# A change to a kernel

A Trainium2 kernel in Tile. Each change is traced through the code before it is run; then its result is given, and at the end why.

## The inputs

From the reference program:

~~~python
D_MODEL = 2048
BATCH = 1
SEQ = 256
DEPTH = 1
MIX_WIDTH = D_MODEL
GROUP_WIDTH = MIX_WIDTH // 4
RET_HEADS = 4
RET_DK = GROUP_WIDTH // (2 * RET_HEADS)
RET_DV = 2 * RET_DK
RET_CHUNK = 128
SSD_INNER = GROUP_WIDTH
SSD_HEADDIM = 64
SSD_HEADS = SSD_INNER // SSD_HEADDIM
SSD_GROUPS = 2
SSD_STATE = 128
SSD_CONV = 4
SSD_CHUNK = 128
SSD_CONV_DIM = SSD_INNER + 2 * SSD_GROUPS * SSD_STATE
DT_MIN = 1e-3
DT_MAX = 1e-1
DIFF_HEADS = 4
DIFF_HD = GROUP_WIDTH // (2 * DIFF_HEADS)
DIFF_QBLOCK = 128
DIL_HEADS = 8
DIL_HD = GROUP_WIDTH // DIL_HEADS
DIL_PATTERNS = ((128, 1), (512, 4), (2048, 16))
FFN_HIDDEN = -(-8 * D_MODEL // (3 * 256)) * 256
IN_COLS = sum(IN_SPLITS)
NORM_EPS = 1e-6
kernel_name = 'hybrid_parallel_head_group_block'
_first_inputs = setup_inputs
_narrow_inputs = setup_inputs
~~~

The reference program's inputs, by name, type and shape:

~~~text
x: float32 [1, 256, 2048]
norm_mix_pre: float32 [1, 2048]
w_in: float32 [1, 2048, 6152]
ret_norm: float32 [1, 512]
ssd_conv_w: float32 [1, 1024, 4]
ssd_conv_b: float32 [1, 1024]
ssd_dt_bias: float32 [1, 8]
ssd_a_log: float32 [1, 8]
ssd_d: float32 [1, 8]
ssd_norm: float32 [1, 512]
diff_lambda: float32 [1, 4, 64]
diff_norm: float32 [1, 128]
w_out: float32 [1, 2048, 2048]
norm_mix_post: float32 [1, 2048]
norm_ffn_pre: float32 [1, 2048]
w_gate: float32 [1, 2048, 5632]
w_up: float32 [1, 2048, 5632]
w_down: float32 [1, 5632, 2048]
norm_ffn_post: float32 [1, 2048]
~~~

## The kernel

This version passes the check below. Parts that the changes do not touch are left out, as marked.

~~~python
from contextlib import ExitStack
import numpy as np
import concourse.bass as bass
import concourse.tile as tile
from concourse import mybir
from concourse.masks import make_identity
from concourse._compat import with_exitstack
F32 = mybir.dt.float32
F32R = mybir.dt.float32r
AF = mybir.ActivationFunctionType
ALU = mybir.AluOpType
AX = mybir.AxisListType
P = 128
S = 256
D = 2048
KT = D // P
FF = 5632
EPS = 1e-6
NEG = -1e30
LAM_INIT = 0.2
W_IN_BLOCKS = [
    ("lv", 5640, 512), ("lq", 4616, 512), ("lk", 5128, 512),
    ("dq", 3080, 512), ("dk", 3592, 512), ("dv", 4104, 512),
    ("sx0", 2048, 384), ("sx1", 2432, 384), ("sx2", 2816, 264), ("sz", 1536, 512),
    ("rqk", 0, 512), ("rv", 512, 512), ("rg", 1024, 512),
]
WARM = 9
CK = 2
FFB = FF // 512
FKT = FF // P
S_UNITS = (0, 2, 4)
S_DOWN = ((0, 1, 5, 8), (0, 1, 3, 5, 7, 8, 10))
X_STEPS = [(0, 1), (1, 2), (2, 4), (4, 6), (6, 8), (8, 10), (10, 12), (12, 14), (14, 16)]
def _pieces(cols, n_kt):
    off, out = 0, []
    for n in cols:
        row = []
        for c in range(n_kt // CK):
            row.append((off, n))
            off += P * CK * n
        out.append(row)
    return out, off
def _pack(w, blocks, n_kt):
    parts = []
    for c0, n in blocks:
        b = w[:, c0:c0 + n].reshape(n_kt // CK, CK, P, n).transpose(0, 2, 1, 3)
        parts.append(np.ascontiguousarray(b).reshape(-1))
    return np.concatenate(parts)
def _pack4(wa, wb, blocks, n_kt):
    parts = []
    for (ca, cb, n) in blocks:
        a, b = (w[:, c:c + n].reshape(n_kt // 2, 2, P, n) for w, c in ((wa, ca), (wb, cb)))
        q = np.stack([a[:, 0], b[:, 1], b[:, 0], a[:, 1]], axis=2)
        parts.append(np.ascontiguousarray(q).reshape(-1))
    return np.concatenate(parts)
def _consts():
    p = np.arange(P, dtype=np.float64)
    h4 = np.arange(4, dtype=np.float64)
    gam = np.log1p(-np.exp2(-5.0 - h4))
    rel = np.arange(S, dtype=np.float64)[None, :] - p[:, None]
    ret = np.where(rel[:, None, :] >= 0, np.exp(gam[None, :, None] * np.maximum(rel, 0)[:, None, :]), 0.0) / 8.0
    dist = p[:, None] - np.arange(S, dtype=np.float64)[None, :] + P
    ok = dist >= 0
    s4 = np.exp2(-8.0 * (h4 + 1.0) / 4)
    dif = np.where(ok[:, None, :], -8.0 * s4[None, :, None] * dist[:, None, :], NEG)
    s8 = np.exp2(-8.0 * (np.arange(8, dtype=np.float64) + 1.0) / 8)
    cnt = ((dist <= 128).astype(np.float64) + (dist % 4 == 0) + (dist % 16 == 0)) * ok
    logc = np.where(cnt > 0, np.log(np.maximum(cnt, 1.0)), 0.0)
    dil = np.where((cnt > 0)[:, None, :], 8.0 * (logc[:, None, :] - s8[None, :, None] * dist[:, None, :]), NEG)
    tri = (p[:, None] <= p[None, :]).astype(np.float64)
    msk = np.concatenate([tri, np.ones((P, P)), tri, 1.0 - tri], axis=1)
    f = lambda a: np.ascontiguousarray(a.astype(np.float32).reshape(P, -1))
    return {"c_ret": f(ret), "c_dif": f(dif), "c_dil": f(dil), "c_msk": f(msk)}
@with_exitstack
def block_kernel(ctx: ExitStack, tc: tile.TileContext, I, out):
    nc = tc.nc
    big = ctx.enter_context(tc.tile_pool(name="big", bufs=34))
    wp = ctx.enter_context(tc.tile_pool(name="wp", bufs=4))
    t2p = ctx.enter_context(tc.tile_pool(name="t2p", bufs=4))
    cst = ctx.enter_context(tc.tile_pool(name="cst", bufs=1))
    sm = ctx.enter_context(tc.tile_pool(name="sm", bufs=2))
    ps_a = ctx.enter_context(tc.tile_pool(name="ps_a", bufs=4, space=bass.MemoryType.PSUM))
    ps_b = ctx.enter_context(tc.tile_pool(name="ps_b", bufs=2, space=bass.MemoryType.PSUM))
    ps_c = ctx.enter_context(tc.tile_pool(name="ps_c", bufs=2, space=bass.MemoryType.PSUM))
    dram = ctx.enter_context(tc.tile_pool(name="dram", bufs=1, space=bass.MemoryType.DRAM))
    count = {"b": 0, "t": 0}
    def T(shape, name, dt=F32):
        count["t"] += 1
        return big.tile(shape, dt, tag="t", name=f"{name}_{count['t']}")
    def T2(n, name):
        count["t"] += 1
        return t2p.tile([P, n], F32, tag="t2", name=f"{name}_{count['t']}")
    def mixps(name):
        count["b"] += 1
        pool = ps_b if count["b"] % 2 else ps_c
        return pool.tile([P, 512], F32, tag="b", name=f"{name}_{count['b']}")
    def accps(name):
        count["b"] += 1
        return ps_a.tile([P, 512], F32, tag="a", name=f"{name}_{count['b']}")
    ident = cst.tile([P, P], F32, name="ident")
    make_identity(nc, ident)
    mhalf = cst.tile([P, 8], F32, name="mhalf")
    nc.vector.memset(mhalf, -0.5)
    ones = cst.tile([P, P], F32, name="ones")
    nc.vector.memset(ones, 1.0)
    nc.scalar.activation(mhalf, mhalf, AF.Copy)
    wps = ps_c.tile([P, 512], F32, tag="b", name="warm_ps")
    for _ in range(WARM):
        nc.tensor.matmul(wps[:, :P], lhsT=ones, rhs=ones, start=True, stop=True)
    def late(ins):
        tc.keep_in_program_order(ins)
    def rsq(ss, n, k, name, rest=EPS):
        a = sm.tile([P, 8], F32, tag="rs_a", name=f"{name}_a")
        nc.gpsimd.tensor_scalar(a[:, :k], ss, 1.0 / n, rest, ALU.mult, ALU.add)
        r = cst.tile([P, 8], F32, name=f"{name}_r")
        nc.gpsimd.tensor_tensor(r[:, :k], a[:, :k], mhalf[:, :k], ALU.pow)
        return r
    def row_scale(ss, n, name):
        nc.vector.tensor_reduce(ss[:, 4:5], ss[:, 0:3], AX.X, ALU.add)
        nc.vector.tensor_scalar(ss[:, 4:5], ss[:, 4:5], 1.0 / n, EPS, ALU.mult, ALU.add)
        return rsq(ss[:, 3:4], n, 1, name, ss[:, 4:5])
    def bc(ap, n):
        return ap.unsqueeze(2).to_broadcast([ap.shape[0], ap.shape[1], n])
    def split_w(src, off, n, held=False, fine=False):
        raw = wp.tile([P, CK * 512], F32, tag="raw", bufs=5, name="raw")
        if held:
            hi, lo = (T([P, CK, 512], q, F32R) for q in ("hi", "lo"))
        else:
            hi, lo = (wp.tile([P, CK, 512], F32R, tag=q, name=q) for q in ("hi", "lo"))
        r3 = raw[:, :CK * n].rearrange("p (c n) -> p c n", c=CK)
        w3 = src[off:off + P * CK * n].rearrange("(p c n) -> p c n", p=P, c=CK)
        for k in [slice(k, k + 1) for k in range(CK)] if fine else [slice(0, CK)]:
            nc.sync.dma_start(r3[:, k, :], w3[:, k, :])
            nc.scalar.copy(hi[:, k, :n], r3[:, k, :])
            nc.vector.tensor_tensor(lo[:, k, :n], r3[:, k, :], hi[:, k, :n].bitcast(F32), ALU.subtract)
        return hi, lo
    def operand(name, n_kt):
        return [T([P, 2, 2, S], name, F32R) for _ in range(n_kt // 2)]
    def part(x, kt, i, cols=slice(0, S)):
        return x[kt // 2][:, kt % 2, i, cols]
    def mm3(acc, x, kt, half, ws, n, first, last):
        a, b = (part(x, kt, i, slice(half * P, (half + 1) * P)) for i in range(2))
        for d, (hi, lo) in zip(acc, ws):
            nc.tensor.matmul(d[:, :n], lhsT=a, rhs=hi[:, kt % CK, :n], start=first, stop=False)
            nc.tensor.matmul(d[:, :n], lhsT=a, rhs=lo[:, kt % CK, :n], start=False, stop=False)
        for d, (hi, lo) in zip(acc, ws):
            nc.tensor.matmul(d[:, :n], lhsT=b, rhs=hi[:, kt % CK, :n], start=False, stop=last)
    def gemm_T(x, src, row, n_kt, accs, group=1, between=None):
        for c0 in range(0, n_kt // CK, group):
            ws = []
            for c in range(c0, c0 + group):
                if between and c in between:
                    between[c]()
                ws.append(split_w(src, *row[c]))
            for j, d in enumerate(accs):
                cols = slice(j * P, (j + 1) * P)
                for k in range(group * CK):
                    kt = c0 * CK + k
                    hi, lo = ws[k // CK]
                    mms = [
                        (d, hi[:, k % CK, cols], x[kt // 2][:, kt % 2].rearrange("p a b -> p (a b)")),
                        (d[:, S:2 * S], lo[:, k % CK, cols], part(x, kt, 0)),
                    ]
                    if kt > 0:
                        mms.reverse()
                    for i, (o, l, r) in enumerate(mms):
                        nc.tensor.matmul(o, lhsT=l, rhs=r, start=kt == 0 and i == 0, stop=kt == n_kt - 1 and i == 1)
    def add_parts(dst, acc):
        nc.scalar.copy(dst, acc[:, :S])
        nc.vector.tensor_tensor(dst, dst, acc[:, S:2 * S], ALU.add)
    def gemm(x, srcs, rows, n, n_kt, accs, skew=0, held=(), between=None):
        n_c = n_kt // CK
        ws = {}
        def piece(c, half):
            if c not in ws:
                ws[c] = [split_w(src, *row[c], c in held) for src, row in zip(srcs, rows)]
            for k in range(CK):
                kt = c * CK + k
                mm3(accs[half], x, kt, half, ws[c], n, kt == 0, kt == n_kt - 1)
        for c in range(n_c + skew):
            if between and c in between:
                between[c]()
            if c < n_c:
                piece(c, 0)
            if c >= skew:
                piece(c - skew, 1)
    def split_T(ps, x, kt0, half):
        cols = slice(half * P, (half + 1) * P)
        for i in range(2):
            v = ps[:, i * 256:(i + 1) * 256].rearrange("p (a b) -> p a b", a=2)
            d1, d2 = (x[kt0 // 2 + i][:, :, q, cols] for q in range(2))
            nc.scalar.copy(d1, v)
            nc.vector.tensor_tensor(d2, v, d1.bitcast(F32), ALU.subtract)
    def spread(rs, name):
        ps = mixps(name)
        for h in range(2):
            d = t2p.tile([P, P], F32, tag="t2", name=f"{name}{h}")
            nc.vector.tensor_scalar(d, ident, rs[h][:, 0:1], None, ALU.mult)
            nc.tensor.matmul(ps[:, h * P:(h + 1) * P], lhsT=ones, rhs=d, start=True, stop=True)
        o = cst.tile([P, S], F32, tag="rs_bc", name=name)
        nc.vector.tensor_copy(o, ps[:, :S])
        return o
    def tr4(src, name, n=4):
        ps = mixps(name)
        for j in range(n):
            nc.tensor.transpose(ps[:, j * P:(j + 1) * P], src[:, j * P:(j + 1) * P], ident)
        return ps
    g_mix = cst.tile([P, KT], F32, name="g_mix")
    nc.scalar.dma_start(g_mix, I["g_mix"])
    xs = operand("xs", KT)
    def prep_x(k0, k1):
        n = k1 - k0
        raw = wp.tile([P, CK * 512], F32, tag="raw", bufs=5, name="rawx")
        nc.sync.dma_start(raw[:, :n * S], I["xT"][k0 * P * S:k1 * P * S].rearrange("(p f) -> p f", p=P))
        for k in range(n):
            kt = k0 + k
            v = raw[:, k * S:(k + 1) * S]
            a, b = part(xs, kt, 0), part(xs, kt, 1)
            nc.scalar.activation(a, v, AF.Copy, scale=g_mix[:, kt:kt + 1])
            nc.vector.scalar_tensor_tensor(b, v, g_mix[:, kt:kt + 1], a.bitcast(F32), ALU.mult, ALU.subtract)
    rs_x = []
    ss_x = [sm.tile([P, 3], F32, tag="ssx", name=f"ssx{h}") for h in range(2)]
    def x_stats(half, q):
        raw = wp.tile([P, CK * 512], F32, tag="raw", bufs=5, name="rawt")
        late(nc.sync.dma_start(raw, I["x"][half * P:(half + 1) * P, q * 1024:(q + 1) * 1024]))
        nc.scalar.activation(raw, raw, AF.Square, accum_out=ss_x[half][:, q:q + 1])
    def load_const(name, src, n):
        t = T([P, n], name)
        late(nc.sync.dma_start(t, src))
        return t
    w_rows, _ = _pieces([n for _, _, n in W_IN_BLOCKS], KT)
    col = {name: i for i, (name, _, _) in enumerate(W_IN_BLOCKS)}
    def project(name, between=None):
        i = col[name]
        n = W_IN_BLOCKS[i][2]
        accs = [[accps(f"{name}{h}")] for h in range(2)]
        gemm(xs, [I["w_in"]], [w_rows[i]], n, KT, accs, between=between)
        return [a[0] for a in accs], n
    def evict(name, func=None, between=None):
        accs, n = project(name, between)
        t = T([P, 2, n], name)
        for h in range(2):
            nc.scalar.activation(t[:, h, :], accs[h][:, :n], func or AF.Copy, scale=rs_x[h][:, 0:1])
        return t
    def project_T(name, out=None, between=None):
        i = col[name]
        nt = W_IN_BLOCKS[i][2] // P
        accs = [accps(f"{name}{j}") for j in range(nt)]
        gemm_T(xs, I["w_in"], w_rows[i], KT, accs, 2, between)
        if out is None:
            out = T([P, nt, S], name + "T")
        for j in range(nt):
            add_parts(out[:, j, :], accs[j])
            nc.vector.tensor_tensor(out[:, j, :], out[:, j, :], rs_bc[0], ALU.mult)
        return out
    ms = [None] * 4
    def mix_out(g, half, o):
        if ms[g] is None:
            ms[g] = operand("ms", 4)
        split_T(tr4(o, "mo"), ms[g], 0, half)
    def softmax_rows(sc, bias, h, stats, base, name):
        t = T2(384, name)
        mx, l = stats
        for i, (lo, hi, b0) in enumerate(((0, 256, 0), (256, 384, 128))):
            nc.vector.tensor_tensor_reduce(
                out=t[:, lo:hi], in0=sc[:, lo:hi], in1=bias[:, h * S + b0:(h + 1) * S], scale=1.0, scalar=-3.0e38,
                op0=ALU.add, op1=ALU.max, accum_out=mx[:, base + i:base + i + 1])
        nc.vector.tensor_scalar(mx[:, base:base + 2], mx[:, base:base + 2], -0.125, None, ALU.mult)
        for i, (lo, hi) in enumerate(((0, 256), (256, 384))):
            nc.scalar.activation(t[:, lo:hi], t[:, lo:hi], AF.Exp, bias=mx[:, base + i:base + i + 1], scale=0.125,
                                 accum_out=l[:, base + i:base + i + 1])
        return t
    def scores(qT, kT, j, name):
        ps = [mixps(f"{name}{i}") for i in range(2)]
        for o, q, k in ((slice(0, 256), slice(128, 256), slice(0, 256)), (slice(256, 384), slice(0, 128), slice(0, 128))):
            for i in range(2):
                r = slice(i * 64, (i + 1) * 64)
                nc.tensor.matmul(ps[i][:, o], lhsT=qT[r, j, q], rhs=kT[r, j, k], start=True, stop=True)
        return ps
    def pairs(n, name):
        ts_ = [T([P, 2, 384], name) for _ in range(n // 2)]
        return [ts_[i // 2][:, i % 2, :] for i in range(n)]
    def transpose_p(pt, p, name):
        ps = tr4(p, name, 3)
        nc.vector.tensor_copy(pt, ps[:, :384])
    def attend(pts, v, width, name):
        outs = []
        for qb in range(2):
            ps = mixps(name)
            for h, pt in enumerate(pts):
                o = ps[:, h * width:(h + 1) * width]
                if qb == 0:
                    nc.tensor.matmul(o, lhsT=pt[:, 256:384], rhs=v[:, 0, h * width:(h + 1) * width],
                                     start=True, stop=True)
                else:
                    for kb in range(2):
                        nc.tensor.matmul(o, lhsT=pt[:, kb * P:(kb + 1) * P], rhs=v[:, kb, h * width:(h + 1) * width],
# ... lines 298 to 302 left out
    prep_x(*steps.pop(0))
    for c in range(KT // CK):
        hl = split_w(I["w_in"], *w_rows[0][c], fine=c < 2)
        while steps and steps[0][0] <= 2 * c + 2:
            prep_x(*steps.pop(0))
        for half in range(2):
            for k in range(CK):
                kt = c * CK + k
                mm3(lv_acc[half], xs, kt, half, [hl], 512, kt == 0, kt == KT - 1)
    def dil_scores():
        mx_l, l_l = (cst.tile([P, 16], F32, name=f"{x}_l") for x in ("mx", "l"))
        pts = pairs(8, "lpt")
        for h in range(8):
            if h % 2 == 0:
                pair = scores(lqT, lkT, h // 2, f"ls{h}")
            sc = pair[h % 2]
            p = softmax_rows(sc, c_dil[h // 4], h % 4, (mx_l, l_l), 2 * h, f"l{h}")
            transpose_p(pts[h], p, f"lpt{h}")
        return pts, l_l
    def dil_out(pts, l_l):
        r_l = cst.tile([P, 16], F32, name="r_l")
        nc.vector.reciprocal(r_l, l_l)
        for qb, ps in enumerate(attend(pts, lv, 64, "lav")):
            o = T2(512, f"lo{qb}")
            r = r_l.rearrange("p (h q) -> p q h", q=2)[:, 1 - qb, :]
            nc.vector.tensor_tensor(o.rearrange("p (h d) -> p h d", h=8), ps.rearrange("p (h d) -> p h d", h=8),
                                    bc(r, 64), ALU.mult)
            mix_out(3, qb, o)
    def head_norm(ps, gain, name, o=None):
        ss = sm.tile([P, 4], F32, tag="ssh", name=name + "ss")
        sq = T2(512, name + "sq")
        nc.scalar.activation(sq, ps, AF.Square)
        nc.vector.tensor_reduce(ss, sq.rearrange("p (h d) -> p h d", h=4), AX.X, ALU.add)
        r = rsq(ss, 128, 4, name)
        if o is None:
            o = T2(512, name + "o")
        o3 = o.rearrange("p (h d) -> p h d", h=4)
        nc.vector.tensor_tensor(o3, ps.rearrange("p (h d) -> p h d", h=4), bc(r[:, :4], 128), ALU.mult)
        nc.vector.tensor_tensor(o3, o3, gain, ALU.mult)
        return o
    def dif_scores():
        c_dif = load_const("cdif", I["c_dif"], 1024)
        lam2 = cst.tile([P, 4], F32, name="lam2")
# ... lines 346 to 351 left out
        mx_d, l_d = (cst.tile([P, 16], F32, name=f"{x}_d") for x in ("mx", "l"))
        r_d = cst.tile([P, 16], F32, name="r_d")
# ... lines 354 to 367 left out
    def dif_out(pts):
        gd = small["g_dif"]
        nc.vector.tensor_scalar(gd, small["g_dif"], 1.0 - LAM_INIT, None, ALU.mult)
        return [head_norm(ps, gd.unsqueeze(1).to_broadcast([P, 4, 128]), f"dn{qb}")
                for qb, ps in enumerate(attend(pts, dv, 128, "dav"))]
    conv_raw = []
    dts = cst.tile([P, 2, 8], F32, name="dts")
# ... lines 375 to 390 left out
    def ssd_decay():
        dt2 = dts.rearrange("p a b -> p (a b)")
        sp = cst.tile([P, 5, 16], F32, name="sp")
# ... lines 394 to 405 left out
        dt_t = cst.tile([P, 2, 8], F32, name="dt_t")
        nc.vector.scalar_tensor_tensor(dt_t.rearrange("p a b -> p (a b)"), pl, 2.0, ab, ALU.mult, ALU.add)
        ea = cst.tile([P, 8], F32, name="ea")
        nc.scalar.activation(ea, small["a_log"], AF.Exp)
        a_t = cst.tile([P, 2, 8], F32, name="a_t")
# ... lines 411 to 414 left out
    def ssd_conv(*tiles):
        for j in tiles:
            xp = conv_raw[j // 3][:, j % 3, :]
            if j % 4 == 0:
                cx.append(T([P, 4, S], f"cx{j}"))
            c = T2(S, f"cc{j}")
            nc.scalar.activation(c, xp[:, 0:S], AF.Identity, scale=conv_w[:, j, 0:1], bias=conv_w[:, j, 4:5])
            for k in range(1, 4):
                nc.vector.scalar_tensor_tensor(c, xp[:, k:k + S], conv_w[:, j, k:k + 1], c, ALU.mult, ALU.add)
            nc.scalar.activation(cx[j // 4][:, j % 4, :], c, AF.Silu)
    def ssd_weights(dt_t, a_t):
        strict = msk[:, 384:512]
        def masked_a(half, mask, name):
            t = T([P, 8, P], name)
            a = a_t[:, half, :]
            if mask is None:
                nc.vector.tensor_copy(t, bc(a, P))
            else:
                nc.vector.tensor_tensor(t, mask.unsqueeze(1).to_broadcast([P, 8, P]), bc(a, P), ALU.mult)
            return t
        a0, a1, ao = masked_a(0, strict, "a0"), masked_a(1, strict, "a1"), masked_a(1, None, "ao")
        ps = mixps("tail")
        nc.tensor.matmul(ps[:, 0:8], lhsT=strict, rhs=a_t[:, 0, :], start=True, stop=True)
        tail = cst.tile([P, 8], F32, name="tail")
# ... lines 439 to 465 left out
    def ssd_out(xdt, xd, mts):
        for lb in range(2):
# ... lines 468 to 478 left out
            ss = sm.tile([P, 2], F32, tag="sss", name="sss")
# ... lines 480 to 489 left out
    def ret_scores():
        rts = pairs(4, "rt")
        for h in range(4):
            r = (h % 2) * 64
            qT, kT = rT[r:r + 64, h // 2, :], rT[r:r + 64, 2 + h // 2, :]
            ps = mixps(f"rs{h}")
            nc.tensor.matmul(ps[:, 0:256], lhsT=kT[:, 0:P], rhs=qT, start=True, stop=True)
            nc.tensor.matmul(ps[:, 256:384], lhsT=kT[:, P:S], rhs=qT[:, P:S], start=True, stop=True)
            t = rts[h]
            nc.vector.tensor_tensor(t[:, 0:256], ps[:, 0:256], c_ret[:, h * S:(h + 1) * S], ALU.mult)
            nc.vector.tensor_tensor(t[:, 256:384], ps[:, 256:384], c_ret[:, h * S:h * S + P], ALU.mult)
        return rts
    def ret_out(rts):
        r_out = T([P, 2, 512], "ro")
        for ib in range(2):
            ps = mixps(f"ry{ib}")
            for h in range(4):
# ... lines 507 to 510 left out
                else:
                    nc.tensor.matmul(o, lhsT=rts[h][:, P:S], rhs=v[:, 0, :], start=True, stop=False)
                    nc.tensor.matmul(o, lhsT=rts[h][:, S:384], rhs=v[:, 1, :], start=False, stop=True)
            head_norm(ps, small["g_ret"].rearrange("p (h d) -> p h d", h=4), f"rn{ib}", r_out[:, ib, :])
        return r_out
    def ret_gate(r_out):
        for ib in range(2):
            nc.vector.tensor_tensor(r_out[:, ib, :], r_out[:, ib, :], rg[:, ib, :], ALU.mult)
            mix_out(0, ib, r_out[:, ib, :])
    def x_scales():
        for h in range(2):
            nc.vector.tensor_tensor(ss_x[h][:, 2:3], ss_x[h][:, 0:1], ss_x[h][:, 1:2], ALU.add)
            rs_x.append(rsq(ss_x[h][:, 2:3], D, 1, f"rsx{h}"))
        rs_bc.append(spread(rs_x, "rsx_bc"))
        for h in range(2):
            nc.scalar.activation(lv[:, h, :], lv_acc[h][0], AF.Copy, scale=rs_x[h][:, 0:1])
    rs_bc = []
    lv = T([P, 2, 512], "lv")
    lqT = project_T("lq", between={
        2: lambda: x_stats(0, 0), 3: lambda: x_stats(0, 1), 4: lambda: x_stats(1, 0), 5: lambda: x_stats(1, 1),
        7: x_scales})
    c_dil = [load_const("cdil", I["c_dil"][:, i * 1024:(i + 1) * 1024], 1024) for i in range(2)]
    msk = cst.tile([P, 512], F32, name="msk")
    late(nc.sync.dma_start(msk, I["c_msk"]))
    small = {}
    for name, n in (("g_ret", 512), ("g_ssd", 512), ("g_dif", 128), ("dt_b", 8), ("a_log", 8), ("d_skip", 8),
                    ("lam", 256)):
        small[name] = cst.tile([P, n], F32, name=name)
        late(nc.sync.dma_start(small[name], I[name].partition_broadcast(P)))
    conv_w = cst.tile([P, 8, 5], F32, name="conv_w")
    late(nc.sync.dma_start(conv_w, I["conv"].rearrange("p (a b) -> p a b", a=8)))
    lkT = project_T("lk")
    dqT = project_T("dq")
# ... lines 544 to 553 left out
    sz = evict("sz", AF.Silu, between={
        2: lambda: ssd_conv(0), 3: lambda: ssd_conv(1), 4: lambda: [mix_out(2, qb, o) for qb, o in enumerate(dif)],
        5: lambda: ssd_conv(2), 6: lambda: ssd_conv(3), 7: lambda: ssd_conv(4)})
    rT = project_T("rqk", between={2: lambda: ssd_conv(5), 3: lambda: ssd_conv(6), 4: lambda: ssd_conv(7)})
    ssd = ssd_weights(*dec)
    c_ret = load_const("cret", I["c_ret"], 1024)
# ... lines 560 to 564 left out
    def bcast_load(name):
        ts_ = [T([P, 1024], f"{name}{q}") for q in range(2)]
        for q in range(2):
            late(nc.sync.dma_start(ts_[q], I[name][q * 1024:(q + 1) * 1024].partition_broadcast(P)))
        return ts_
    def norm_block(b, half, ps, gain, og, ss, name):
        j = t2p.tile([P, 512], F32, tag="t2", name=f"{name}j")
        nc.scalar.activation(j, ps, AF.Square, accum_out=ss[half][:, b:b + 1])
        nc.vector.tensor_tensor(og[half][b // 2][:, (b % 2) * 512:(b % 2 + 1) * 512], ps,
                                gain[b // 2][:, (b % 2) * 512:(b % 2 + 1) * 512], ALU.mult)
    g_post = bcast_load("g_post")
    ms[0] = operand("ms", 4)
    mk = ms[3] + ms[2] + ms[1] + ms[0]
    wo_rows, _ = _pieces([512] * 4, KT)
    og = [[T([P, 1024], f"og{h}{q}") for q in range(2)] for h in range(2)]
    ss_o = [cst.tile([P, 5], F32, name=f"sso{h}") for h in range(2)]
    for b in range(4):
        accs = [[accps(f"wo{b}{h}")] for h in range(2)]
        gemm(mk, [I["w_out"]], [wo_rows[b]], 512, KT, accs, *((8, (4, 5, 6, 7)) if b == 3 else ()),
             between={4: lambda: ret_gate(ret)} if b == 0 else None)
        for h in range(2):
            norm_block(b, h, accs[h][0], g_post, og, ss_o, f"wo{b}{h}")
    xr = [[T([P, 1024], f"xr{h}{q}") for q in range(2)] for h in range(2)]
    g_ffn = cst.tile([P, KT], F32, name="g_ffn")
    late(nc.sync.dma_start(g_ffn, I["g_ffn"]))
    for h in range(2):
        for q in range(2):
            late(nc.sync.dma_start(xr[h][q], I["x"][h * P:(h + 1) * P, q * 1024:(q + 1) * 1024]))
    hs = operand("hs", KT)
    rs_f, ss_f = [], []
    def residual(h):
        r = row_scale(ss_o[h], D, f"rso{h}")
        for b in range(4):
            cols = slice((b % 2) * 512, (b % 2 + 1) * 512)
            x = xr[h][b // 2][:, cols]
            nc.vector.scalar_tensor_tensor(x, og[h][b // 2][:, cols], r[:, 0:1], x, ALU.mult, ALU.add)
    def gained(h, b):
        ps = tr4(xr[h][b // 2][:, (b % 2) * 512:(b % 2 + 1) * 512], f"xT{h}{b}")
        for k in range(4):
            kt = b * 4 + k
            v = ps[:, k * P:(k + 1) * P]
            d1, d2 = (part(hs, kt, i, slice(h * P, (h + 1) * P)) for i in range(2))
            nc.scalar.activation(d1, v, AF.Copy, scale=g_ffn[:, kt:kt + 1])
            nc.vector.scalar_tensor_tensor(d2, v, g_ffn[:, kt:kt + 1], d1.bitcast(F32), ALU.mult, ALU.subtract)
    def x_norm(h):
        ss_f.append(cst.tile([P, 5], F32, name=f"ssf{h}"))
        for b in range(4):
            cols = slice((b % 2) * 512, (b % 2 + 1) * 512)
            nc.scalar.activation(T2(512, f"xj{h}{b}"), xr[h][b // 2][:, cols], AF.Square,
                                 accum_out=ss_f[h][:, b:b + 1])
        rs_f.append(row_scale(ss_f[h], D, f"rsf{h}"))
    x_mid = dram.tile([P, 4, 1024], F32, name="x_mid")
    def spill(h):
        for q in range(2):
            nc.sync.dma_start(x_mid[:, 2 * h + q, :], xr[h][q])
    residual(0)
    for b in range(4):
        gained(0, b)
    residual(1)
    def split_to(hi, lo, v):
        nc.scalar.copy(hi, v)
        nc.vector.tensor_tensor(lo, v, hi.bitcast(F32), ALU.subtract)
    def combine(x):
        s = T2(512, "cs").rearrange("p (j t) -> p j t", j=4)
        a11, a21, a12, a22 = (x[:, k, i * P:(i + 1) * P] for k in range(2) for i in range(2))
        nc.vector.tensor_tensor(s[:, 0, :], a21, a22, ALU.subtract)
        nc.vector.tensor_tensor(s[:, 1, :], s[:, 0, :], a11, ALU.subtract)
        nc.vector.tensor_tensor(s[:, 2, :], a11, a21, ALU.subtract)
        nc.vector.tensor_tensor(s[:, 3, :], a12, s[:, 1, :], ALU.add)
        o = T([P, 2, 4, P], "cmb", F32R)
        split_to(o[:, 0], o[:, 1], s)
        return o
    def load4(src, i):
        n = 4 * P * 512
        w = src[i * n:(i + 1) * n].rearrange("(p c n) -> p c n", p=P, c=4)
        out = []
        for k in range(2):
            raw = wp.tile([P, CK * 512], F32, tag="raw", bufs=5, name="raw")
            r3 = raw.rearrange("p (c n) -> p c n", c=CK)
            nc.sync.dma_start(r3, w[:, 2 * k:2 * k + 2, :])
            out.append(r3)
        return out
    def split_new(v):
        hi, lo = (wp.tile([P, CK, 512], F32R, tag=q, name=q) for q in ("hi", "lo"))
        n = v.shape[1]
        split_to(hi[:, :n, :], lo[:, :n, :], v)
        return hi, lo
    def bank(m, name):
        if name not in m:
            pool, tag = {"m": (ps_a, "a"), "q": (ps_a, "a")}.get(
                name[0], (ps_b if name in ("b2", "b3") else ps_c, "b"))
            m[name] = pool.tile([P, 512], F32, tag=tag, name=f"{name}_{count['t']}")
            return m[name], True
        return m[name], False
    def mm1(m, name, xa, xb, hi, lo, last):
        o, first = bank(m, name)
        nc.tensor.matmul(o, lhsT=xa, rhs=hi, start=first, stop=False)
        nc.tensor.matmul(o, lhsT=xa, rhs=lo, start=False, stop=False)
        nc.tensor.matmul(o, lhsT=xb, rhs=hi, start=False, stop=last)
    def xpart(x, u, k, h):
        return [x[u][:, k, i, h * P:(h + 1) * P] for i in range(2)]
    def seven(m, src, i, x, u, cmb, last):
        ad, bc_ = load4(src, i)
        ta, tb = T([P, 2, 512], "ta"), T([P, 2, 512], "tb")
        nc.vector.tensor_tensor(ta, ad, bc_[:, 0:1, :].to_broadcast([P, 2, 512]), ALU.add)
        w0 = split_new(ad)
        nc.vector.tensor_tensor(tb[:, 0, :], ta[:, 0, :], ad[:, 1, :], ALU.add)
        nc.vector.tensor_tensor(tb[:, 1, :], tb[:, 0, :], bc_[:, 1, :], ALU.add)
        wa = split_new(ta)
        wc = split_new(bc_[:, 1:2, :])
        wb = split_new(tb)
        s = lambda j: [cmb[:, i, j, :] for i in range(2)]
        for name, (xa, xb), (hi, lo), k in (
                ("m1", xpart(x, u, 0, 0), w0, 0), ("b3", s(3), w0, 1), ("q5", s(0), wa, 0), ("m7", s(2), wa, 1),
                ("b2", xpart(x, u, 1, 0), wc, 0), ("m6", s(1), wb, 0), ("b4", xpart(x, u, 1, 1), wb, 1)):
            mm1(m, name, xa, xb, hi[:, k, :], lo[:, k, :], last and name[0] != "b")
    def eight(m, src, i, x, u, last=False, halves=(0, 1), ws=None):
        if ws is None:
            ws = [split_new(v) for v in load4(src, i)]
        (w0, w1) = ws
        for h in halves:
            for name, k, (hi, lo), j in (("b2" if h == 0 else "b4", 0, w0, 0), ("b3" if h == 0 else "b8", 1, w0, 1),
                                         ("b3" if h == 0 else "b8", 0, w1, 0), ("b2" if h == 0 else "b4", 1, w1, 1)):
                end = last and (name, j) in (("b3", 0), ("b8", 0), ("b2", 1), ("b4", 1)) and w1 is ws[1] and j + k == (
                    0 if name in ("b3", "b8") else 2)
                mm1(m, name, *xpart(x, u, k, h), hi[:, j, :], lo[:, j, :], end)
        return ws
    def sums(m, g, v):
        nc.scalar.copy(g[:, 0, :], m["m1"])
        nc.vector.tensor_tensor(v[:, 0, :], g[:, 0, :], m["m6"], ALU.add)
        nc.vector.tensor_tensor(g[:, 1, :], v[:, 0, :], m["m7"], ALU.add)
        nc.vector.tensor_tensor(v[:, 0, :], v[:, 0, :], m["q5"], ALU.subtract)
        nc.vector.tensor_tensor(v[:, 1, :], m["q5"], g[:, 1, :], ALU.subtract)
    def join(m, g, v, h):
        if h == 0:
            nc.vector.tensor_tensor(g[:, 0, :], g[:, 0, :], m["b2"], ALU.add)
            nc.vector.tensor_tensor(v[:, 0, :], m["b3"], v[:, 0, :], ALU.subtract)
        else:
            nc.vector.tensor_tensor(g[:, 1, :], g[:, 1, :], m["b4"], ALU.add)
            nc.vector.tensor_tensor(v[:, 1, :], v[:, 1, :], m["b8"], ALU.add)
    cmb = {}
    def combine_hs(u):
        x = T2(512, f"cx{u}").rearrange("p (k t) -> p k t", k=2)
        nc.vector.tensor_tensor(x, hs[u][:, :, 0, :].bitcast(F32), hs[u][:, :, 1, :].bitcast(F32), ALU.add)
        cmb[u] = combine(x)
    fr, _ = _pieces([512], KT)
    accs = [[accps(f"ff{h}{i}") for i in range(2)] for h in range(2)]
    gemm(hs, [I["w_g"], I["w_u"]], [fr[0], fr[0]], 512, KT, accs, 4, (2, 3, 4, 7),
         {1: lambda: gained(1, 0), 2: lambda: gained(1, 1), 3: lambda: gained(1, 2), 4: lambda: gained(1, 3),
          5: lambda: [x_norm(h) for h in range(2)], 6: lambda: combine_hs(S_UNITS[0]),
          8: lambda: combine_hs(S_UNITS[1]), 9: lambda: combine_hs(S_UNITS[2])})
    for h in range(2):
        spill(h)
    sg = []
    for h in range(2):
        sg.append(t2p.tile([P, 512], F32, tag="t2", name=f"sg{h}"))
        nc.scalar.activation(sg[h], accs[h][0], AF.Silu, scale=rs_f[h][:, 0:1])
        nc.vector.scalar_tensor_tensor(sg[h], accs[h][1], rs_f[h][:, 0:1], sg[h], ALU.mult, ALU.mult)
    ft, fs, fcmb = [], {}, {}
    def turn(b, f):
        ft.append(T([P, 4, S], f"ft{b}"))
        for h in range(2):
            ps = ps_c.tile([P, 512], F32, tag="b", name=f"fT{b}{h}")
            for j in range(4):
                nc.tensor.transpose(ps[:, j * P:(j + 1) * P], f[h][:, j * P:(j + 1) * P], ident)
            nc.scalar.copy(ft[b][:, :, h * P:(h + 1) * P], ps.rearrange("p (a b) -> p a b", a=4))
    def hidden(u):
        if u in fs:
            return
        v = ft[u // 2][:, 2 * (u % 2):2 * (u % 2) + 2, :]
        fs[u] = operand("fs", 2)[0]
        split_to(fs[u][:, :, 0, :], fs[u][:, :, 1, :], v)
        if u in S_DOWN[0] + S_DOWN[1]:
            fcmb[u] = combine(v)
    f = sg
    for b in range(1, FFB):
        m = {}
        g, v = T([P, 2, 512], "g"), T([P, 2, 512], "v")
        for u in range(KT // CK):
            i = (b - 1) * (KT // CK) + u
            if u in S_UNITS:
                seven(m, I["w_gu"], i, hs, u, cmb[u], u == S_UNITS[-1])
            else:
                eight(m, I["w_gu"], i, hs, u, u == KT // CK - 1)
            if u == 0:
                turn(b - 1, f)
            if u == S_UNITS[-1] + 1:
                sums(m, g, v)
            if u == 6 and b >= FFB - 2:
                hidden(b - FFB + 2)
        for h in range(2):
            join(m, g, v, h)
        for h in range(2):
            nc.scalar.activation(g[:, h, :], g[:, h, :], AF.Silu, scale=rs_f[h][:, 0:1])
            nc.vector.scalar_tensor_tensor(v[:, h, :], v[:, h, :], rs_f[h][:, 0:1], g[:, h, :], ALU.mult, ALU.mult)
        f = [v[:, h, :] for h in range(2)]
    n_u = FKT // CK
    oe = [[None, None], [None, None]]
    ss_e = [cst.tile([P, 5], F32, name=f"sse{h}") for h in range(2)]
    for q in range(2):
        g_end = T([P, 1024], f"g_end{q}")
        late(nc.sync.dma_start(g_end, I["g_end"][q * 1024:(q + 1) * 1024].partition_broadcast(P)))
        m = {}
        held = {}
        g = v = None
        skew = 2 if q == 1 else 0
        def out_half(h):
            join(m, g, v, h)
            oe[h][q] = T([P, 1024], f"oe{h}{q}")
            for j, t in enumerate((g, v)):
                k = t2p.tile([P, 512], F32, tag="t2", name=f"wd{q}{h}j")
                nc.scalar.activation(k, t[:, h, :], AF.Square, accum_out=ss_e[h][:, 2 * q + j:2 * q + j + 1])
                nc.vector.tensor_tensor(oe[h][q][:, j * 512:(j + 1) * 512], t[:, h, :],
                                        g_end[:, j * 512:(j + 1) * 512], ALU.mult)
        for u in range(n_u):
            hidden(u)
            i = q * n_u + u
            if u in S_DOWN[q]:
                seven(m, I["w_down"], i, fs, u, fcmb[u], u == S_DOWN[q][-1])
            elif u < n_u - skew:
                eight(m, I["w_down"], i, fs, u, u == n_u - 1)
            else:
                held[u] = eight(m, I["w_down"], i, fs, u, u == n_u - 1, halves=(0,))
            if q == 0 and u == 1:
                turn(FFB - 1, f)
            if u == S_DOWN[q][-1] + 1:
                g, v = T([P, 2, 512], "g"), T([P, 2, 512], "v")
                sums(m, g, v)
        if q == 1:
            xr = [[T([P, 1024], f"xe{h}{k}") for k in range(2)] for h in range(2)]
            for h in range(2):
                for k in range(2):
                    late(nc.sync.dma_start(xr[h][k], x_mid[:, 2 * h + k, :]))
        out_half(0)
        for u, ws in held.items():
            eight(m, None, None, fs, u, u == n_u - 1, halves=(1,), ws=ws)
        if q == 0:
            out_half(1)
            continue
        for h in range(2):
# ... lines 805 to 807 left out
            for b in range(4):
                cols = slice((b % 2) * 512, (b % 2 + 1) * 512)
                x = xr[h][b // 2][:, cols]
                nc.vector.scalar_tensor_tensor(x, oe[h][b // 2][:, cols], r[:, 0:1], x, ALU.mult, ALU.add)
                nc.sync.dma_start(out[h * P:(h + 1) * P, b * 512:(b + 1) * 512], x)
def _layout(i):
    x = np.ascontiguousarray(i["x"][0])
    xT = x.reshape(S, KT, P).transpose(2, 1, 0).reshape(P, KT * S)
    wo = i["w_out"][0]
    wo = np.concatenate([wo[g * 512:(g + 1) * 512] for g in (3, 2, 1, 0)], axis=0)
    wg, wu = i["w_gate"][0], i["w_up"][0]
    c4 = [(b * 512, 512) for b in range(4)]
    cw = np.concatenate([i["ssd_conv_w"][0], i["ssd_conv_b"][0][:, None]], axis=1)
    arrays = {
        "x": x,
        "xT": np.concatenate([xT[:, a * S:b * S].reshape(-1) for a, b in X_STEPS]),
        "g_mix": i["norm_mix_pre"][0].reshape(KT, P).T,
        "g_ffn": i["norm_ffn_pre"][0].reshape(KT, P).T,
        "g_post": i["norm_mix_post"][0],
        "g_end": i["norm_ffn_post"][0],
# ... lines 828 to 834 left out
        "conv": cw.reshape(8, P, 5).transpose(1, 0, 2).reshape(P, 40),
        "w_in": _pack(i["w_in"][0], [(c, n) for _, c, n in W_IN_BLOCKS], KT),
        "w_out": _pack(wo, c4, KT),
        "w_g": _pack(wg, [(0, 512)], KT),
        "w_u": _pack(wu, [(0, 512)], KT),
        "w_gu": _pack4(wg, wu, [(b * 512, b * 512, 512) for b in range(1, FFB)], KT),
        "w_down": _pack4(i["w_down"][0], i["w_down"][0], [(0, 512, 512), (1024, 1536, 512)], FKT),
        **_consts(),
    }
    return {k: np.ascontiguousarray(v) for k, v in arrays.items()}
def kernel(**inputs):
    import concourse.bacc as bacc
    from concourse.bass_utils import run_bass_kernel_spmd
    arrays = _layout({k: np.asarray(v) for k, v in inputs.items()})
    nc = bacc.Bacc("TRN2", target_bir_lowering=False, num_devices=1)
    aps = {
        k: nc.dram_tensor(f"in_{k}", a.shape, mybir.dt.from_np(a.dtype), kind="ExternalInput").ap()
        for k, a in arrays.items()
    }
    out = nc.dram_tensor("out_0", (S, D), F32, kind="ExternalOutput").ap()
    with tile.TileContext(nc) as tc:
        block_kernel(tc, aps, out)
    r = run_bass_kernel_spmd(nc, [{f"in_{k}": a for k, a in arrays.items()}], core_ids=[0])
    return r.results[0]["out_0"].reshape(1, S, D)
~~~

## The check

Each version is built for the chip and then run in the instruction-level simulator with its race detector on. The run must end, and the outputs must be finite and agree with the reference within bounds. A version can fail by a data race, a semaphore race, a deadlock, NaN or inf, wrong values, a read of memory that it has not written, or a refusal by the build. The simulator fills memory that was never written with NaN and refuses most reads of bytes that still belong to an earlier tile. Tile gives a tile its slot at its first write; tiles of one tag take their slots in the order in which the code first writes them, while other ready work may be reordered; a deadlock over slots is found when the kernel is built.

## Change 1, to the kernel above

~~~diff
--- before.py
+++ after.py
@@ -28,8 +28,8 @@
 CK = 2
 FFB = FF // 512
 FKT = FF // P
-S_UNITS = (0, 2, 4)
-S_DOWN = ((0, 1, 5, 8), (0, 1, 3, 5, 7, 8, 10))
+S_UNITS = (0, 2, 4, 6)
+S_DOWN = ((3, 7, 11, 15), (1, 3, 5, 7, 9, 11, 15))
 X_STEPS = [(0, 1), (1, 2), (2, 4), (4, 6), (6, 8), (8, 10), (10, 12), (12, 14), (14, 16)]
 def _pieces(cols, n_kt):
     off, out = 0, []
@@ -50,7 +50,7 @@
     parts = []
     for (ca, cb, n) in blocks:
         a, b = (w[:, c:c + n].reshape(n_kt // 2, 2, P, n) for w, c in ((wa, ca), (wb, cb)))
-        q = np.stack([a[:, 0], b[:, 1], b[:, 0], a[:, 1]], axis=2)
+        q = np.stack([a[:, 0], b[:, 0], b[:, 1], a[:, 1]], axis=2)
         parts.append(np.ascontiguousarray(q).reshape(-1))
     return np.concatenate(parts)
 def _consts():
@@ -634,14 +634,15 @@
         o = T([P, 2, 4, P], "cmb", F32R)
         split_to(o[:, 0], o[:, 1], s)
         return o
-    def load4(src, i):
+    def load4(src, i, *parts):
         n = 4 * P * 512
         w = src[i * n:(i + 1) * n].rearrange("(p c n) -> p c n", p=P, c=4)
         out = []
-        for k in range(2):
+        for k in parts:
             raw = wp.tile([P, CK * 512], F32, tag="raw", bufs=5, name="raw")
-            r3 = raw.rearrange("p (c n) -> p c n", c=CK)
-            nc.sync.dma_start(r3, w[:, 2 * k:2 * k + 2, :])
+            v = w[:, k, :]
+            r3 = raw[:, :v.shape[1] * 512].rearrange("p (c n) -> p c n", c=v.shape[1])
+            nc.sync.dma_start(r3, v)
             out.append(r3)
         return out
     def split_new(v):
@@ -663,32 +664,47 @@
         nc.tensor.matmul(o, lhsT=xb, rhs=hi, start=False, stop=last)
     def xpart(x, u, k, h):
         return [x[u][:, k, i, h * P:(h + 1) * P] for i in range(2)]
-    def seven(m, src, i, x, u, cmb, last):
-        ad, bc_ = load4(src, i)
-        ta, tb = T([P, 2, 512], "ta"), T([P, 2, 512], "tb")
-        nc.vector.tensor_tensor(ta, ad, bc_[:, 0:1, :].to_broadcast([P, 2, 512]), ALU.add)
-        w0 = split_new(ad)
-        nc.vector.tensor_tensor(tb[:, 0, :], ta[:, 0, :], ad[:, 1, :], ALU.add)
-        nc.vector.tensor_tensor(tb[:, 1, :], tb[:, 0, :], bc_[:, 1, :], ALU.add)
-        wa = split_new(ta)
-        wc = split_new(bc_[:, 1:2, :])
-        wb = split_new(tb)
-        s = lambda j: [cmb[:, i, j, :] for i in range(2)]
-        for name, (xa, xb), (hi, lo), k in (
-                ("m1", xpart(x, u, 0, 0), w0, 0), ("b3", s(3), w0, 1), ("q5", s(0), wa, 0), ("m7", s(2), wa, 1),
-                ("b2", xpart(x, u, 1, 0), wc, 0), ("m6", s(1), wb, 0), ("b4", xpart(x, u, 1, 1), wb, 1)):
-            mm1(m, name, xa, xb, hi[:, k, :], lo[:, k, :], last and name[0] != "b")
     def eight(m, src, i, x, u, last=False, halves=(0, 1), ws=None):
         if ws is None:
-            ws = [split_new(v) for v in load4(src, i)]
-        (w0, w1) = ws
+            ws = [split_new(v) for v in load4(src, i, slice(0, 2), slice(2, 4))]
         for h in halves:
-            for name, k, (hi, lo), j in (("b2" if h == 0 else "b4", 0, w0, 0), ("b3" if h == 0 else "b8", 1, w0, 1),
-                                         ("b3" if h == 0 else "b8", 0, w1, 0), ("b2" if h == 0 else "b4", 1, w1, 1)):
-                end = last and (name, j) in (("b3", 0), ("b8", 0), ("b2", 1), ("b4", 1)) and w1 is ws[1] and j + k == (
-                    0 if name in ("b3", "b8") else 2)
-                mm1(m, name, *xpart(x, u, k, h), hi[:, j, :], lo[:, j, :], end)
+            n0, n1 = ("b2", "b3") if h == 0 else ("b4", "b8")
+            for name, k, w, j in ((n0, 0, 0, 0), (n1, 0, 0, 1), (n1, 1, 1, 0), (n0, 1, 1, 1)):
+                hi, lo = ws[w]
+                mm1(m, name, *xpart(x, u, k, h), hi[:, j, :], lo[:, j, :], last and w == 1)
         return ws
+    def fifteen(m, src, i, x, u, cmb, last, end=False):
+        s = lambda j: [cmb[:, i, j, :] for i in range(2)]
+        def prod(*items):
+            for name, (xa, xb), (hi, lo), k in items:
+                mm1(m, name, xa, xb, hi[:, k, :], lo[:, k, :], last and name[0] != "b")
+        def part8(w):
+            k = 0 if w is w0e else 1
+            for h in range(2):
+                names = ("b2", "b3") if h == 0 else ("b4", "b8")
+                for j in range(2):
+                    mm1(m, names[j ^ k], *xpart(x, u + 1, k, h), w[0][:, j, :], w[1][:, j, :], end and k == 1)
+        ad, c_ = load4(src, i, slice(0, 3, 2), slice(3, 4))
+        n = 4 * P * 512
+        w4 = src[i * n:(i + 1) * n].rearrange("(p c n) -> p c n", p=P, c=4)
+        ta = T([P, 2, 512], "ta")
+        nc.sync.dma_start(ta, w4[:, 0:2, :])
+        nc.gpsimd.dma_start(ta, w4[:, 1:3, :], accum_op=ALU.add)
+        tb = T([P, 2, 512], "tb")
+        r0, r1 = load4(src, i + 1, slice(0, 2), slice(2, 4))
+        w0 = split_new(ad)
+        prod(("m1", xpart(x, u, 0, 0), w0, 0), ("b3", s(3), w0, 1))
+        w0e = split_new(r0)
+        nc.vector.tensor_tensor(tb[:, 0, :], ta[:, 0, :], ad[:, 1, :], ALU.add)
+        nc.vector.tensor_tensor(tb[:, 1, :], tb[:, 0, :], c_[:, 0, :], ALU.add)
+        part8(w0e)
+        wa = split_new(ta)
+        prod(("q5", s(0), wa, 0), ("m7", s(2), wa, 1))
+        wc = split_new(c_)
+        wb = split_new(tb)
+        prod(("b2", xpart(x, u, 1, 0), wc, 0), ("m6", s(1), wb, 0), ("b4", xpart(x, u, 1, 1), wb, 1))
+        w1 = split_new(r1)
+        part8(w1)
     def sums(m, g, v):
         nc.scalar.copy(g[:, 0, :], m["m1"])
         nc.vector.tensor_tensor(v[:, 0, :], g[:, 0, :], m["m6"], ALU.add)
@@ -711,8 +727,7 @@
     accs = [[accps(f"ff{h}{i}") for i in range(2)] for h in range(2)]
     gemm(hs, [I["w_g"], I["w_u"]], [fr[0], fr[0]], 512, KT, accs, 4, (2, 3, 4, 7),
          {1: lambda: gained(1, 0), 2: lambda: gained(1, 1), 3: lambda: gained(1, 2), 4: lambda: gained(1, 3),
-          5: lambda: [x_norm(h) for h in range(2)], 6: lambda: combine_hs(S_UNITS[0]),
-          8: lambda: combine_hs(S_UNITS[1]), 9: lambda: combine_hs(S_UNITS[2])})
+          5: lambda: [x_norm(h) for h in range(2)], **{c: (lambda u=u: combine_hs(u)) for c, u in zip((6, 8, 9, 10), S_UNITS)}})
     for h in range(2):
         spill(h)
     sg = []
@@ -724,7 +739,7 @@
     def turn(b, f):
         ft.append(T([P, 4, S], f"ft{b}"))
         for h in range(2):
-            ps = ps_c.tile([P, 512], F32, tag="b", name=f"fT{b}{h}")
+            ps = accps(f"fT{b}{h}")
             for j in range(4):
                 nc.tensor.transpose(ps[:, j * P:(j + 1) * P], f[h][:, j * P:(j + 1) * P], ident)
             nc.scalar.copy(ft[b][:, :, h * P:(h + 1) * P], ps.rearrange("p (a b) -> p a b", a=4))
@@ -743,15 +758,14 @@
         for u in range(KT // CK):
             i = (b - 1) * (KT // CK) + u
             if u in S_UNITS:
-                seven(m, I["w_gu"], i, hs, u, cmb[u], u == S_UNITS[-1])
-            else:
+                fifteen(m, I["w_gu"], i, hs, u, cmb[u], u == S_UNITS[-1], u == KT // CK - 2)
+            elif u - 1 not in S_UNITS:
                 eight(m, I["w_gu"], i, hs, u, u == KT // CK - 1)
-            if u == 0:
-                turn(b - 1, f)
-            if u == S_UNITS[-1] + 1:
+            if u == 4 and b == FFB - 1:
+                hidden(0)
+            if u == S_UNITS[-1]:
                 sums(m, g, v)
-            if u == 6 and b >= FFB - 2:
-                hidden(b - FFB + 2)
+        turn(b - 1, f)
         for h in range(2):
             join(m, g, v, h)
         for h in range(2):
@@ -777,17 +791,21 @@
                 nc.vector.tensor_tensor(oe[h][q][:, j * 512:(j + 1) * 512], t[:, h, :],
                                         g_end[:, j * 512:(j + 1) * 512], ALU.mult)
         for u in range(n_u):
-            hidden(u)
             i = q * n_u + u
             if u in S_DOWN[q]:
-                seven(m, I["w_down"], i, fs, u, fcmb[u], u == S_DOWN[q][-1])
+                fifteen(m, I["w_down"], i, fs, u, fcmb[u], u == S_DOWN[q][-1])
+            elif u - 1 in S_DOWN[q]:
+                pass
             elif u < n_u - skew:
                 eight(m, I["w_down"], i, fs, u, u == n_u - 1)
             else:
                 held[u] = eight(m, I["w_down"], i, fs, u, u == n_u - 1, halves=(0,))
-            if q == 0 and u == 1:
+            if q == 0 and u == 0:
                 turn(FFB - 1, f)
-            if u == S_DOWN[q][-1] + 1:
+            for k in (u + 1, u + 2):
+                if k < n_u:
+                    hidden(k)
+            if u == S_DOWN[q][-1]:
                 g, v = T([P, 2, 512], "g"), T([P, 2, 512], "v")
                 sums(m, g, v)
         if q == 1:
~~~

### Trace

1. Hunks in order.
 - `S_UNITS`, `S_DOWN`: which units take the seven-product path.
 - `_pack4`: DRAM order of the four blocks.
 - `load4`: takes slices, cuts `raw` (tag raw, 5 slots).
 - `seven` removed; `eight` reindexed; `fifteen` added (units i and i+1, tags raw, hi/lo with 4 slots, t with 34 slots, all eight PSUM banks, an accumulating GpSimd DMA).
 - `between` dict: a fourth `combine_hs`.
 - `turn`: PSUM from `ps_c` to `ps_a`.
 - Block loop: calls to `fifteen`, `hidden(0)`, `sums` right after the last `fifteen`, `turn` at the end.
 - Down loop: the same, with `hidden` called ahead.

2. Packing. Unit data are now A0, B0, B1, A1 in c = 0..3. `slice(0, 3, 2)` picks c = 0 and 2, so `ad` = (A0, B1), as the removed code had. `slice(3, 4)` gives `c_` = A1 with shape [P,1,512], and `raw[:, :512]` matches. `ta` is loaded from c 0:2 = (A0, B0), then c 1:3 = (B0, B1) is added: (A0+B0, B0+B1). The old `ta` was (A0+B0, B1+B0). `tb0 = ta0 + ad1` = A0+B0+B1 and `tb1 = tb0 + c_` adds A1. All equal the old operands, and the seven product tuples are unchanged.

3. `eight`. ws[0] = (A0, B0), ws[1] = (B1, A1). The tuples are (n0,k0,A0), (n1,k0,B0), (n1,k1,B1), (n0,k1,A1). n0 is b2/b4 (column A), n1 is b3/b8 (column B). Correct for both halves.

4. `part8`. With `w0e`, k = 0: `names[j ^ 0]` sends A0 to b2/b4 and B0 to b3/b8. With `w1`, k = 1: j=0 (B1) goes to names[1], j=1 (A1) to names[0]. Right. `w is w0e` compares tuples, and `w0e` is bound before the first call. The stationary operand is `xpart(x, u + 1, k, h)` and the data come from `load4(src, i + 1, ...)`, the same unit.

5. Are units skipped or doubled? Block loop, u=0..7: `fifteen` at 0,2,4,6; odd u fail `u - 1 not in S_UNITS`. All 8 are covered once. Down q=0: eight 0,1,2; fifteen 3 (+4), 7 (+8), 11 (+12), 15 (+16); the rest eight up to 21. q=1: fifteen 1,3,5,7,9,11,15 cover 1..12 and 15,16; 20 and 21 are held. No pair reaches 20.

6. Start and stop. `bank` gives start on a name's first use; each name has its own 2 KiB bank. The Trainium skill's PSUM page says `first_mm` clears written-bits over the whole bank, and no two groups share one here. Stops: m1, q5, m7, m6 get `last` once at u=6 (block) or 15 (down). For b banks, u=6 has `end` true (KT//CK-2 = 6), and `part8(w1)` is the last writer of b2, b3, b4, b8, each once. In down the final eight sets stop with `w == 1`, once per name; held 21 closes b2/b3, then later b4/b8.

7. PSUM slots. b8 now opens at u=0, so `ps_c` (2 slots) is full with b4 and b8. Would `turn` deadlock there? It moved to `accps`, in `ps_a`. In a block, `sums` at u=6 reads m1, m6, m7, q5 before `turn` in code order, so all four slots come free, and `turn` needs two. The last two of the next block's m banks wait on the copies into `ft`. In down, `turn(FFB - 1, f)` runs at u=0, before any m bank opens at u=3. That leaves no cycle.

8. `sums` right after the last `fifteen`: reads only m banks, complete after `fifteen(6)` or `fifteen(15)`. `g` is read by `join` later. Each vector op has one PSUM input.

9. `turn` late: `f` is the previous `v`, or `sg` for b=1. `sg` holds two of four t2 slots through block 1; no T2 call falls in that block, since `hidden` first runs at b=10. `ft` indices stay 0..9 in the blocks and 10 in down.

10. Who writes `fs` before its read? `hidden(0)` at b=10, u=4 reads ft[0], appended at the end of b=1. Down u=0 uses fs[0], then `turn` appends ft[10], then hidden(1), hidden(2). u=2 makes 3 and 4; `fifteen(3)` reads fs[3], fs[4], fcmb[3]. In general u-1 makes u+1. fcmb covers 1,3,5,7,9,11,15. `hidden(21)` comes at u=19. q=1 returns early.

11. Slots of tag t, as 34 is close. Last block: hs 8, cmb 4, ft 10, g/v 2, old v 1, ta/tb 2, fs 1 = 28. Gate gemm at c=7: hs 8, xr 4, held 12, cmb 1 = 25. Down at fifteen(15): fs 0..16 is 17, fcmb 7, ft[8..10] 3, g_end 1, ta/tb 2 = 30. End of q=0: fs 22, fcmb 7, g_end 1, g/v 2, oe 2 = 34, which just fits. The old set {0,1,3,5,7,8,10} also has 7 members. q=1 at fifteen(1): fs 21, fcmb 7, oe 2, g_end 1, ta/tb 2 = 33. Fits.

12. Tags raw and hi/lo. Raw: four per `fifteen`, five slots; each is read by its split and the tb adds, none waiting on a later raw. hi/lo order is w0, w0e, wa, wc, wb, w1: wb takes w0's slot after m1/b3, w1 takes w0e's after `part8(w0e)`, both already earlier on TensorE. `wc` is written only at row 0 and read with k=0. Held units 20 and 21 take exactly four pairs, with none after them.

13. The accumulating DMA. `nc.gpsimd.dma_start(ta, w4[:, 1:3, :], accum_op=ALU.add)`: accumulation is SWDGE only per the skill's DMA page, and it is issued from GpSimd, both sides float32, 1024 elements per partition, each destination element named once. That page warns an accumulate reads its destination and writes later, so the SP load must have landed. Both write the tile `ta`, so the tracked write-after-write puts a completion wait between them. The next reader, `tb[:, 0, :]`, depends on the accumulate. GpSimd neighbours are other such DMAs and small `rsq` ops; none waits on something behind it.

14. `between`: zip gives 6→0, 8→2, 9→4, 10→6; the gemm runs c to 11, so cmb[6] is built. hs is complete after c=4. `u=u` binds each value.

15. Accuracy: one more of eight units takes the combined form, still with three split products and float32 sums. Growth is slight; the bounds are not shown.

16. Weighing: no fault found. The riskiest access is the accumulate into `ta`, closed by the shared-tile dependency between the two `dma_start` lines. Next is the exact 34 at the end of q=0, closed by the count in step 11. What remains is whether the builder takes the stepped slice and the accumulate, and the error margin. Forecast: it should pass.

Verdict before the run: it passes the check (chance of passing: 82 in 100).

### Result

The version passed the check. It also gave the right result on a Trainium2 chip.

## Why change 1 passed

A near version deadlocked:

~~~text
DeadlockException: Deadlock detected!
Tile fT00_4316 (needed by I-4317, InstMatmult from kernel.py::742) is waiting for a slot of tag 'b' of pool 'ps_c' (bufs=2); all of that tag's slots are held by b4_157_4261, b8_157_4265.
Tile raw_4421 (needed by I-4422, InstDMACopy from kernel.py::645) is waiting for a slot of tag 'raw' (without tag= or offset=, a tile's tag is its name) of pool 'wp' (bufs=8); all of that tag's slots are held by raw_4328, raw_4330, raw_4332, raw_4338, raw_4411, raw_4413, raw_4415, raw_4419.
If the tiles on a line above must be live at the same time, raise bufs= for their tag or give some of them another tag.
  line 871, in kernel: with tile.TileContext(nc) as tc:
~~~

From that version to this one (the hunks that bear on the fault; 9 others are left out):

~~~diff
--- before.py
+++ after.py
@@ -738,5 +740,5 @@
         ft.append(T([P, 4, S], f"ft{b}"))
         for h in range(2):
-            ps = ps_c.tile([P, 512], F32, tag="b", name=f"fT{b}{h}")
+            ps = accps(f"fT{b}{h}")
             for j in range(4):
                 nc.tensor.transpose(ps[:, j * P:(j + 1) * P], f[h][:, j * P:(j + 1) * P], ident)
@@ -757,13 +759,12 @@
             i = (b - 1) * (KT // CK) + u
             if u in S_UNITS:
-                fifteen(m, I["w_gu"], i, hs, u, cmb[u], u == S_UNITS[-1])
+                fifteen(m, I["w_gu"], i, hs, u, cmb[u], u == S_UNITS[-1], u == KT // CK - 2)
             elif u - 1 not in S_UNITS:
                 eight(m, I["w_gu"], i, hs, u, u == KT // CK - 1)
-            if u == 0:
-                turn(b - 1, f)
-            if u == 4 and b >= FFB - 2:
-                hidden(b - FFB + 2)
+            if u == 4 and b == FFB - 1:
+                hidden(0)
             if u == S_UNITS[-1]:
                 sums(m, g, v)
+        turn(b - 1, f)
         for h in range(2):
             join(m, g, v, h)
~~~

The easiest break is the PSUM slot for `turn`. `fifteen` at u=0 runs `part8` for both halves, so b4 and b8 both open in the first unit. They take the two slots of `ps_c` and keep them until `join` after the u loop. The near version called `turn(b - 1, f)` at u=0 with `ps_c.tile(... tag="b", name=f"fT{b}{h}")`. Its fT00 needed a slot whose holders, b4 and b8, could be released only by `join`, and here `join` waits behind fT00: the copy out of fT00 is the first write of `ft`, and the later `tb`, `g` and `v` tiles of tag t are first written after it. The message names fT00 and its holders, b4 and b8; that `join` waits behind fT00 is read from the code. Its raw line is likely the same stall seen from the loads behind it.

Two edits hold together here. `ps = accps(f"fT{b}{h}")` leaves `ps_c`, and `turn(b - 1, f)` stands after the loop. The pool alone would not do: `fifteen(0)` also opens m1, q5, m7 and m6, all four slots of `ps_a`, and these are free only after `sums` at u=6. In the down loop `turn(FFB - 1, f)` at u=0 precedes the first m bank, opened at u=3, while b4 and b8 already fill `ps_c`.

The deciding rule, given by the message and the stated slot behaviour, is that when all of its tag's slots are held a tile waits until a holder is released, and first writes of a tag follow code order.

The trace in hindsight. The forecast was right. Step 7 decided it: it asked about `turn` in a full `ps_c` and closed it with `accps` and `sums` before `turn`. Step 10 is false in "u=2 makes 3 and 4": `hidden(3)` already ran at u=1, and u=2 makes only 4. Step 11 is false in counting "ft 10" beside ta/tb in the last block: ft[9] is appended only after the loop, so 9 stand there and the sum is 27, not 28. Its later totals of 30, 34 and 33 recount correctly. The pass settles step 16's doubts about the stepped slice, the accumulating DMA and the error margin; step 15's margin was a guess. No step rested on left-out lines.

To carry over. When a change makes long-lived PSUM accumulators open earlier in a loop, list the slots each pool has left at every transpose or scratch tile inside it, and check that the holders' last readers come before that tile in code order.
